# A change to a kernel

A Trainium2 kernel in Tile for eight cores. Each change is traced through the code before it is run; then its result is given, and at the end why.

## The inputs

From the reference program:

~~~python
D_MODEL = 1024
BATCH = 1
SEQ = 512
DEPTH = 1
NSA_HEADS = 8
NSA_KV_GROUPS = 2
NSA_HEAD_DIM = 64
CMP_LEN = 32
CMP_STRIDE = 16
CMP_HIDDEN = 256
SEL_BLOCK = 64
SEL_TOPK = 16
WINDOW = 512
MLA_HEADS = 8
MLA_NOPE = 64
MLA_ROPE = 32
MLA_V = 64
MLA_Q_RANK = 384
MLA_KV_RANK = 256
ROPE_THETA = 10000.0
D_FF = 4 * D_MODEL
Q_BLOCK = 128
EPS = 1e-6
FORCE_BONUS = 1000.0
NSA_HG = NSA_HEADS // NSA_KV_GROUPS
NSA_Q_DIM = NSA_HEADS * NSA_HEAD_DIM
NSA_KV_DIM = NSA_KV_GROUPS * NSA_HEAD_DIM
IN_SPLITS = (NSA_Q_DIM, NSA_KV_DIM, NSA_KV_DIM, NSA_KV_DIM, NSA_KV_DIM, NSA_KV_DIM, NSA_KV_DIM,
             3 * NSA_HEADS, MLA_Q_RANK, MLA_KV_RANK, MLA_ROPE, D_MODEL, D_MODEL)
IN_DIM = sum(IN_SPLITS)
kernel_name = 'hybrid_nsa_mla_gated_block'
_drawn_inputs = setup_float32
def setup_float32(seed: int = 0) -> dict:
    key = jax.random.key(0)
    ks = jax.random.split(key, 24)
    f32 = jnp.float32
    def nrm(k, shape, scale):
        return jax.random.normal(k, (DEPTH,) + shape, f32) * scale
    def gain(k, n):
        return 1.0 + 0.05 * jax.random.normal(k, (DEPTH, n), f32)
    dqk = MLA_NOPE + MLA_ROPE
    return {
        'x': jax.random.normal(ks[0], (BATCH, SEQ, D_MODEL), f32),
        'c': jax.random.normal(ks[1], (BATCH, D_MODEL), f32),
        'w_ada': nrm(ks[2], (D_MODEL, 6 * D_MODEL), 0.5 * D_MODEL ** -0.5),
        'b_ada': nrm(ks[3], (6 * D_MODEL,), 0.01),
        'g_mix': gain(ks[4], D_MODEL),
        'w_in': nrm(ks[5], (D_MODEL, IN_DIM), D_MODEL ** -0.5),
        'pe_ck': nrm(ks[6], (CMP_LEN, NSA_HEAD_DIM), 0.1),
        'w_ck1': nrm(ks[7], (CMP_LEN * NSA_HEAD_DIM, CMP_HIDDEN), (CMP_LEN * NSA_HEAD_DIM) ** -0.5),
        'w_ck2': nrm(ks[8], (CMP_HIDDEN, NSA_HEAD_DIM), CMP_HIDDEN ** -0.5),
        'pe_cv': nrm(ks[9], (CMP_LEN, NSA_HEAD_DIM), 0.1),
        'w_cv1': nrm(ks[10], (CMP_LEN * NSA_HEAD_DIM, CMP_HIDDEN), (CMP_LEN * NSA_HEAD_DIM) ** -0.5),
        'w_cv2': nrm(ks[11], (CMP_HIDDEN, NSA_HEAD_DIM), CMP_HIDDEN ** -0.5),
        'g_cq': gain(ks[12], MLA_Q_RANK),
        'w_uq': nrm(ks[13], (MLA_Q_RANK, MLA_HEADS * dqk), MLA_Q_RANK ** -0.5),
        'g_ckv': gain(ks[14], MLA_KV_RANK),
        'w_uk': nrm(ks[15], (MLA_KV_RANK, MLA_HEADS * MLA_NOPE), MLA_KV_RANK ** -0.5),
        'w_uv': nrm(ks[16], (MLA_KV_RANK, MLA_HEADS * MLA_V), MLA_KV_RANK ** -0.5),
        'w_o_nsa': nrm(ks[17], (NSA_Q_DIM, D_MODEL), NSA_Q_DIM ** -0.5),
        'w_o_mla': nrm(ks[18], (MLA_HEADS * MLA_V, D_MODEL), (MLA_HEADS * MLA_V) ** -0.5),
        'w_out': nrm(ks[19], (D_MODEL, D_MODEL), D_MODEL ** -0.5),
        'g_mlp': gain(ks[20], D_MODEL),
        'w_fc1': nrm(ks[21], (D_MODEL, D_FF), D_MODEL ** -0.5),
        'w_fc2': nrm(ks[22], (D_FF, D_MODEL), D_FF ** -0.5),
        'g_final': 1.0 + 0.05 * jax.random.normal(ks[23], (D_MODEL,), f32),
    }
def setup_float32(seed=0):
    import zlib
    import numpy as np
    out = dict(_drawn_inputs(seed))
    spreads = {}
    factors = {'b_ada': 3.367,
     'g_mix': 4.93,
     'pe_ck': 8.0,
     'w_ck1': 2.674,
     'pe_cv': 6.42,
     'g_cq': 8.0,
     'g_ckv': 8.0,
     'g_mlp': 3.844}
    for name, (base, spread) in spreads.items():
        noise = np.random.default_rng([zlib.crc32(name.encode()), seed]).standard_normal(out[name].shape)
        drawn = base * np.exp(spread * noise) if base else spread * noise
        out[name] = __import__('jax').numpy.asarray(drawn.astype(out[name].dtype))
    for name, factor in factors.items():
        out[name] = (out[name] * factor).astype(out[name].dtype)
    return out
def setup_inputs():
    return {k: jnp.asarray(v).astype(jnp.bfloat16) for k, v in setup_float32(0).items()}
~~~

## The kernel

This version passes the check below. Parts that the changes do not touch are left out, as marked.

~~~python
import numpy as np
from concourse import mybir, bass
RG = [list(range(8))]
ACT = mybir.ActivationFunctionType
ALU = mybir.AluOpType
AX = mybir.AxisListType
BF = mybir.dt.bfloat16
FH = mybir.dt.float16
F32 = mybir.dt.float32
EPS = 1e-6
BIG = 1e30
def input_shard_spec():
    a = ("core_a", "core_b", "hbm")
    b = ("core_b", "hbm")
    return {
        "c": (None, a),
        "w_ada": (None, a, None),
        "w_uq": (None, None, a),
        "w_uk": (None, None, a),
        "w_uv": (None, None, a),
        "w_ck1": (None, b, None),
        "w_cv1": (None, b, None),
# ... lines 23 to 30 left out
C_ONE, C_QM, C_SLOPE, C_VAL = 0, 8, 10, 11
NT = 12
H_MQ, H_BLK, H_FOLD, H_CE = 0, 128, 256, 320
NH = 352
# ... lines 35 to 37 left out
    core = np.zeros((8, 128, NT), np.float32)
# ... lines 39 to 64 left out
    return core, np.concatenate([h, c], 1).astype(f), w.astype(f), np.eye(128, dtype=f), j.astype(f)
def kernel(tc, ins, outs):
    nc = tc.nc
    V, A, P, T, SP = nc.vector, nc.scalar, nc.gpsimd, nc.tensor, nc.sync
# ... lines 69 to 77 left out
    with tc.sbuf_pool(name="sb", bufs=1) as sb, tc.sbuf_pool(name="rot", bufs=3) as rot, tc.psum_pool(name="ps", bufs=2) as ps:
        def S(shape, dt, name):
            return sb.tile(shape, dt, name=name)
        def PT(tag, shape=(128, 512), dt=F32):
            return ps.tile(list(shape), dt, tag=tag, name=tag)
# ... lines 83 to 86 left out
        x_sb = S([128, 4, 1024], BF, "x_sb")
        prm0 = S([64, 128], BF, "prm0")
        prm = S([48, 128], BF, "prm")
        core = S([128, NT], F32, "core")
# ... lines 91 to 93 left out
        jrow = S([1, 512], FH, "jrow")
        A.dma_start(out=adaw[:, 0:2048], in_=ins["w_ada"][0][:, 0:2048])
        A.dma_start(out=x_sb[:, 0], in_=x_tok[:, 0])
        SP.dma_start(out=i16[:], in_=i_t[:, :])
        SP.dma_start(out=ccol[:], in_=ins["c"][0].rearrange("(p o) -> p o", o=1))
        SP.dma_start(out=x_sb[:, 1], in_=x_tok[:, 1])
        SP.dma_start(out=x_sb[:, 2], in_=x_tok[:, 2])
        SP.dma_start(out=x_sb[:, 3], in_=x_tok[:, 3])
        for nm, lo, n in (("b_ada", 0, 48), ("g_mix", 48, 8), ("g_mlp", 56, 8)):
            P.dma_start(out=prm0[lo:lo + n, :], in_=ins[nm][0].rearrange("(c p) -> c p", p=128))
        AB = S([128, 8, 16], F32, "AB")
        AC = S([128, 8, 32], F32, "AC")
        L = S([128, 8, 512], FH, "L")
        LS = S([128, 8, 4], F32, "LS")
        KX = S([128, 2, 512], FH, "KX")
        VG = S([128, 8, 154], FH, "VG")
        HC = S([128, 8, 4, 31], FH, "HC")
        O = [S([128, 8, 256], BF, f"O{i}") for i in range(2)]
        Y = [S([128, 8, 256], BF, f"Y{i}") for i in range(2)]
        X2 = [S([128, 8, 256], BF, f"X2{i}") for i in range(2)]
        XS = S([128, 8, 4], F32, "XS")
        XF = S([128, 4, 128], BF, "XF")
        RS = [S([128, 8, 128], BF, f"RS{i}") for i in range(4)]
        OT = [S([128, 1024], BF, f"OT{i}") for i in range(4)]
        phalf = S([128, 8], F32, "phalf")
        V.memset(phalf[:], 0.5)
        epsc = S([128, 1], F32, "epsc")
        V.memset(epsc[:], EPS)
        mhalf = S([128, 8], F32, "mhalf")
# ... lines 123 to 133 left out
        with tc.collective(
            replica_groups=RG,
            shared_outs=[t[:] for t in (AB, AC, L, LS, KX, VG, HC, XS, XF, *O, *Y, *X2, *RS, *OT)],
            sems=24,
        ) as cc:
            sems = list(cc.sems)
            def exch(dst, src, repeat=None, rearrange=None, sizes=None):
                sm = sems.pop(0)
                inc = cc.remote_dma_broadcast_einops(dst, src, remote_sem=sm, repeat=repeat, rearrange=rearrange, sizes=sizes)
                cc.wait_inc(sm, inc, acquire=[dst])
            AG = "R p f -> S p R f"
            with tc.manual_schedule(engines={mybir.EngineType.PE, mybir.EngineType.Activation, mybir.EngineType.DVE, mybir.EngineType.SP}):
# ... lines 146 to 158 left out
                def warm(n, src):
                    wp = PT("m")
                    for i in range(n):
                        T.matmul(wp[:], lhsT=adaw[:, 0:128], rhs=src, start=True, stop=True)
# ... lines 163 to 183 left out
                def col(lo, n):
                    return win[:, :, bass.ds(lo, n)]
                def loads(gate, *pairs, eng=SP):
                    for o_, i_ in pairs:
                        d = eng.dma_start(out=o_, in_=i_)
                        tc.add_manual_dep(d.ins, gate.ins.name, mybir.DependencyInfo(mybir.DependencyClass.Sync, mybir.DependencyReason.DATA), reason="loads behind an exchange")
# ... lines 190 to 226 left out
                def sq_act(xi, acc_, n):
                    A.activation(out=xj[:, 0, 0:n], in_=xi, func=ACT.Square, accum_out=acc_)
                def sq_dve(xi, acc_, n):
                    V.scalar_tensor_tensor(out=xj[:, 1, 0:n], in0=xi, scalar=1.0, in1=xi, op0=ALU.mult, op1=ALU.mult, accum_out=acc_)
# ... lines 231 to 241 left out
                def diag_act(o_, sc):
                    A.activation(out=o_, in_=i16[:], func=ACT.Copy, scale=sc)
                def diag_dve(o_, sc):
                    V.tensor_scalar(out=o_, in0=i16[:], scalar1=sc, scalar2=None, op0=ALU.mult)
# ... lines 246 to 248 left out
                def make_h(k):
                    xp_ = PT("ab"[k % 2])
                    for tt in range(4):
                        T.matmul(xp_[:, tt * 128:(tt + 1) * 128], lhsT=x_sb[:, tt, k * 128:(k + 1) * 128], rhs=dx[:, tt], start=True, stop=True)
                    if k % 2 == 0:
                        V.tensor_scalar(out=hT[:, k], in0=xp_[:], scalar1=Amix[:, k:k + 1], scalar2=mod[:, k:k + 1], op0=ALU.mult, op1=ALU.add)
                    else:
                        A.activation(out=hT[:, k], in_=xp_[:], func=ACT.Identity, scale=Amix[:, k:k + 1], bias=mod[:, k:k + 1])
                def proj(pt, w):
                    return [lambda k=k: T.matmul(pt, lhsT=w(k), rhs=hT[:, k], start=(k == 0), stop=(k == 7)) for k in range(8)]
                def run(*lists):
                    n = max(len(l) for l in lists)
                    pos = [0] * len(lists)
                    for i in range(n):
                        for j, l in enumerate(lists):
                            while pos[j] < len(l) and pos[j] * n < (i + 1) * len(l):
                                l[pos[j]]()
                                pos[j] += 1
# ... lines 267 to 301 left out
                QZ = S([128, 512], FH, "QZ")
# ... lines 303 to 306 left out
                BJ = S([128, 512], F32, "BJ")
                A.activation(out=BJ[:], in_=bj[:], func=ACT.Copy, scale=core[:, C_SLOPE:C_SLOPE + 1])
                V.scalar_tensor_tensor(out=BJ[:, 384:512], in0=hc[:, H_MQ:H_MQ + 128], scalar=BIG, in1=BJ[:, 384:512], op0=ALU.mult, op1=ALU.add)
                BZ = S([128, 512], F32, "BZ")
# ... lines 311 to 322 left out
                VM = S([128, 4, 65], FH, "VM")
                P.memset(VM[:, :, 64:65], 1.0)
                VC = S([31, 65], FH, "VC")
                P.memset(VC[:, 64:65], 1.0)
                one24 = S([128, 3, 8], F32, "one24")
                for i in range(3):
                    P.tensor_copy(out=one24[:, i], in_=core[:, C_ONE:C_ONE + 8])
                pe16 = S([128, 8], FH, "pe16")
                V.tensor_copy(pe16[:], prmT[:, 64:72])
                zl = PT("c")
                run(proj(zl[:], lambda k: wl[:, k, :]))
                lat = S([128, 512], FH, "lat")
                sql = S([128, 512], BF, "sql")
                A.activation(out=sql[:], in_=zl[:], func=ACT.Square)
                A.activation(out=lat[:], in_=zl[:], func=ACT.Copy, scale=gvec[:, 0:1])
                ck2 = ins["w_ck2"][0].rearrange("(s p) d -> p s d", p=128)
                cv2 = ins["w_cv2"][0].rearrange("(s p) d -> p s d", p=128)
                def branch(q, k, v, nm, bias, dve_copies):
                    st = {}
                    nb = S([128, 4], F32, nm + "nb")
                    js, ps_, pt = {}, {}, {}
                    def smax(qt):
                        n = (qt + 1) * 128
                        s = PT("a")
                        T.matmul(s[:, 0:n], lhsT=q[:, qt * 128:n], rhs=k(0, n), start=True, stop=True)
                        j = js[qt] = rot.tile([128, 512], F32, tag="j", name="j", bufs=3)
                        V.tensor_tensor_reduce(out=j[:, 0:n], in0=s[:, 0:n], in1=bias[:, 384 - qt * 128:512], scale=1.0, scalar=3.0e38, op0=ALU.add, op1=ALU.min, accum_out=nb[:, qt:qt + 1])
                    def sexp(qt):
                        n = (qt + 1) * 128
                        p = ps_[qt] = rot.tile([128, 512], FH, tag="p", name="p", bufs=4)
                        A.activation(out=p[:, 0:n], in_=js[qt][:, 0:n], func=ACT.Exp, scale=-1.0, bias=nb[:, qt:qt + 1])
                    def turn(qt):
                        n = (qt + 1) * 128
                        tp = PT("b", dt=FH)
                        for kt in range(qt + 1):
                            T.transpose(tp[:, kt * 128:(kt + 1) * 128], ps_[qt][:, kt * 128:(kt + 1) * 128], i16[:])
                        t = pt[qt] = rot.tile([128, 512], FH, tag="pt", name="pt", bufs=5)
                        if qt in dve_copies:
                            V.tensor_copy(t[:, 0:n], tp[:, 0:n])
                        else:
                            A.activation(out=t[:, 0:n], in_=tp[:, 0:n], func=ACT.Copy)
                    def pv(qt):
                        if "o" not in st:
                            st["o"] = PT("c", (128, 4, 65))
                        for kt in range(qt + 1):
                            T.matmul(st["o"][:, qt], lhsT=pt[qt][:, kt * 128:(kt + 1) * 128], rhs=v(kt), start=(kt == 0), stop=(kt == qt))
                    def F(fn):
                        return [lambda i=i: fn(i) for i in range(4)]
                    return F(smax), F(sexp), F(turn), F(pv), st
                def vg(br):
                    return lambda kt: VG[:, bass.ds(pe_group + kt, 1), br * 65:br * 65 + 65].rearrange("p o d -> p (o d)")
                def norm(den, gcol, nm):
                    w = S([128, 4], F32, nm + "rw")
                    V.reciprocal(w[:], den)
                    if gcol is not None:
                        V.tensor_tensor(out=w[:], in0=w[:], in1=gate[:, :, gcol], op=ALU.mult)
                    return w
                def bc(w):
                    return w[:].unsqueeze(2).to_broadcast([128, 4, 64])
                QM = S([128, 512], FH, "QM")
                KM = S([128, 512], FH, "KM")
                o_tok = S([128, 4, 128], BF, "o_tok")
                acc = S([128, 4, 64], F32, "acc")
                gate = S([128, 4, 3], F32, "gate")
                s_max, s_exp, s_turn, s_pv, s_st = branch(QZ, lambda a, b: KX[:, 0, a:b], vg(0), "s", BJ, ())
                w_max, w_exp, w_turn, w_pv, w_st = branch(QZ, lambda a, b: KX[:, 1, a:b], vg(1), "w", BJ, ())
                m_max, m_exp, m_turn, m_pv, m_st = branch(QM, lambda a, b: KM[:, a:b], lambda kt: VM[:, kt], "m", BZ, (2, 3))
                zc = PT("c", (128, 248))
                zcm = [lambda k=k: T.matmul(zc[:], lhsT=wkc[:, k], rhs=hTf[:, bass.ds(pe_off + k * 512, 496)].rearrange("p (c e) -> p c e", e=16)[:, :, 0:8], start=(k == 0), stop=(k == 7)) for k in range(8)]
                s_max[0]()
                s_exp[0]()
                s_max[1]()
                zcm[0]()
# ... lines 396 to 408 left out
                lsum = S([128, 2, 4], F32, "lsum")
                V.tensor_reduce(out=lsum[:, 0], in_=LS[:, 0:3].rearrange("p r c -> p c r"), axis=AX.X, op=ALU.add)
                V.tensor_scalar(out=lsum[:, 0], in0=lsum[:, 0], scalar1=96.0 / 384, scalar2=96.0 * EPS, op0=ALU.mult, op1=ALU.add)
                V.tensor_reduce(out=lsum[:, 1], in_=LS[:, 3:5].rearrange("p r c -> p c r"), axis=AX.X, op=ALU.add)
# ... lines 413 to 451 left out
                gt24 = S([128, 4, 3, 8], F32, "gt24")
                V.tensor_tensor(out=gt24[:].rearrange("p t i h -> p t (i h)"), in0=VG[:, 0:4, 130:154], in1=one24[:].rearrange("p i h -> p (i h)").unsqueeze(1).to_broadcast([128, 4, 24]), op=ALU.mult)
                V.tensor_reduce(out=gate[:].rearrange("p t i -> p (t i)"), in_=gt24[:].rearrange("p t i h -> p (t i) h"), axis=AX.X, op=ALU.add)
                V.tensor_tensor(out=kab[64:128, :], in0=qk[64:128, :], in1=wt[64:128, 512:1024], op=ALU.mult)
                V.tensor_copy(uq[:, :, 96:112], uq[:, :, 80:96])
# ... lines 457 to 459 left out
                hpart = S([128, 4, 31], FH, "hpart")
                g_hid = V.tensor_tensor(out=hpart[:], in0=hidq[:, :, :, 0:31].rearrange("p k h c -> p (k h) c"), in1=hbias[:].unsqueeze(2).to_broadcast([128, 4, 31]), op=ALU.add)
                exch(HC[:], hpart[:], repeat="R p v f -> S p R v f")
                loads(
                    g_hid,
                    (adaw[:, 2048:4096], ins["w_ada"][0][:, 2048:4096]),
                    (adaw[:, 4096:6144], ins["w_ada"][0][:, 4096:6144]),
                    (wg[:, :, 0, :], col(pid * 128 + 1976, 128)),
                    (wg[:, :, 1, :], col(pid * 128 + 3000, 128)),
                    (xr[:], x_tok[:, :, bass.ds(pid * 128, 128)]),
                    (wo[0:64], ins["w_o_nsa"][0].rearrange("(s p) n -> p s n", p=64)),
                    (wo[64:128], ins["w_o_mla"][0].rearrange("(s p) n -> p s n", p=64)),
                    (wout[:], ins["w_out"][0].rearrange("(s p) n -> p s n", p=128)),
                    (w1[:, 0:2], w1v[:, 0:2]),
                    (w1[:, 2:4], w1v[:, 2:4]),
                    (w1[:, 4:6], w1v[:, 4:6]),
                    (w1[:, 6:8], w1v[:, 6:8]),
                )
                w_max[2]()
                w_exp[2]()
                rqp = PT("m")
                for tt in range(4):
                    T.matmul(rqp[:, tt * 128:(tt + 1) * 128], lhsT=rqk[:, 0, tt:tt + 1].to_broadcast([128, 128]), rhs=i16n[:], start=True, stop=True)
                tabq = S([128, 512], F32, "tabq")
                V.tensor_tensor(out=tabq[:], in0=rqp[:], in1=wt[:, 0:512], op=ALU.mult)
                qp, kp = PT("a"), PT("c")
                for s in range(3):
                    T.matmul(qp[:], lhsT=uq[:, s], rhs=L[:, s], start=(s == 0), stop=(s == 2))
                V.tensor_tensor(out=QM[:], in0=qp[:], in1=tabq[:], op=ALU.mult)
                rkp = PT("m")
                for tt in range(4):
                    T.matmul(rkp[0:64, tt * 128:(tt + 1) * 128], lhsT=rqk[:, 1, tt:tt + 1].to_broadcast([128, 64]), rhs=i16[:], start=True, stop=True)
                rkb = S([64, 512], F32, "rkb")
                A.activation(out=rkb[:], in_=rkp[0:64, :], func=ACT.Copy)
                for s in range(2):
                    T.matmul(kp[0:64, :], lhsT=ukv[:, s, 0:64], rhs=L[:, 3 + s], start=(s == 0), stop=(s == 1))
                V.tensor_tensor(out=KM[0:64, :], in0=kp[0:64, :], in1=rkb[:], op=ALU.mult)
                krf = PT("c")
                T.matmul(krf[64:128, :], lhsT=hc[64:128, H_FOLD:H_FOLD + 64], rhs=kab[64:128, :], start=True, stop=True)
                A.activation(out=KM[64:128, :], in_=krf[64:128, :], func=ACT.Copy)
                w_max[3]()
                w_exp[3]()
                w_turn[0]()
                w_turn[1]()
                vp = PT("m", (128, 4, 64))
                for tt in range(4):
                    for s in range(2):
                        T.matmul(vp[:, tt], lhsT=L[:, 3 + s, tt * 128:(tt + 1) * 128], rhs=ukv[:, s, 64:128], start=(s == 0), stop=(s == 1))
                V.tensor_tensor(out=VM[:, :, 0:64], in0=vp[:], in1=rqk[:, 1].unsqueeze(2).to_broadcast([128, 4, 64]), op=ALU.mult)
                m_max[0]()
                m_exp[0]()
                m_max[1]()
                m_exp[1]()
                run(s_pv)
                w_turn[2]()
                hsum = PT("m", (128, 4, 31))
                for i in range(4):
                    T.matmul(hsum[:].rearrange("p v c -> p (v c)"), lhsT=i16[:], rhs=HC[:, bass.ds(pe_group + i, 1)].rearrange("p o v c -> p (o v c)"), start=(i == 0), stop=(i == 3))
                hth = S([128, 4, 31], F32, "hth")
                A.activation(out=hth[:], in_=hsum[:], func=ACT.Tanh, scale=0.5)
                m_max[2]()
                w_turn[3]()
                hid = S([128, 4, 31], FH, "hid")
                V.scalar_tensor_tensor(out=hid[:], in0=hth[:], scalar=1.0, in1=hsum[:], op0=ALU.add, op1=ALU.mult)
                m_exp[2]()
                m_max[3]()
                m_turn[0]()
                ckp = PT("m", (128, 2, 64))
                for h2 in range(2):
                    T.matmul(ckp[:, 0, 0:31], lhsT=w2c[:, 0, h2], rhs=hid[:, h2], start=(h2 == 0), stop=(h2 == 1))
                for h2 in range(2):
                    T.matmul(ckp[0:31, 1, :], lhsT=hid[:, 2 + h2], rhs=w2c[:, 1, h2, 0:64], start=(h2 == 0), stop=(h2 == 1))
                KC = S([128, 31], FH, "KC")
                V.tensor_scalar(out=KC[:], in0=ckp[:, 0, 0:31], scalar1=0.5, scalar2=None, op0=ALU.mult)
                V.tensor_scalar(out=VC[:, 0:64], in0=ckp[0:31, 1, :], scalar1=0.5, scalar2=None, op0=ALU.mult)
                A.activation(out=gate[:], in_=gate[:], func=ACT.Tanh, scale=0.5)
                m_exp[3]()
                run(w_pv)
                m_turn[1]()
                cs = PT("m", (128, 4, 31))
                for qt in range(4):
                    T.matmul(cs[:, qt], lhsT=QZ[:, qt * 128:(qt + 1) * 128], rhs=KC[:], start=True, stop=True)
                csm = S([128, 4, 31], F32, "csm")
                V.tensor_tensor(out=csm[:], in0=cs[:], in1=cmb[:], op=ALU.add)
                cnb = S([128, 4], F32, "cnb")
                V.tensor_reduce(out=cnb[:], in_=csm[:], axis=AX.X, op=ALU.min)
                V.tensor_tensor(out=csm[:], in0=cnb[:].unsqueeze(2).to_broadcast([128, 4, 31]), in1=csm[:], op=ALU.subtract)
                V.tensor_scalar(out=gate[:], in0=gate[:], scalar1=0.5, scalar2=0.5, op0=ALU.mult, op1=ALU.add)
                m_turn[2]()
                cp = S([128, 4, 31], FH, "cp")
                A.activation(out=cp[:], in_=csm[:], func=ACT.Exp)
                sw = norm(s_st["o"][:, :, 64], 1, "s")
                V.tensor_tensor(out=acc[:], in0=s_st["o"][:, :, 0:64], in1=bc(sw), op=ALU.mult)
                m_turn[3]()
                ctp = PT("m", (31, 512))
                for qt in range(4):
                    T.matmul(ctp[:, qt * 128:(qt + 1) * 128], lhsT=cp[:, qt], rhs=i16[:], start=True, stop=True)
                cpt = S([31, 512], FH, "cpt")
                A.activation(out=cpt[:], in_=ctp[:], func=ACT.Copy)
                ww = norm(w_st["o"][:, :, 64], 2, "w")
                tmp = S([128, 4, 64], F32, "tmp")
                V.tensor_tensor(out=tmp[:], in0=w_st["o"][:, :, 0:64], in1=bc(ww), op=ALU.mult)
                V.tensor_tensor(out=acc[:], in0=acc[:], in1=tmp[:], op=ALU.add)
                zg0 = PT("a")
                pg0 = proj(zg0[:], lambda k: wg[:, k, 0])
                run(m_pv)
                pg0[0]()
                co = PT("a", (128, 4, 65))
                for qt in range(4):
                    T.matmul(co[:, qt], lhsT=cpt[:, qt * 128:(qt + 1) * 128], rhs=VC[:], start=True, stop=True)
                cw = norm(co[:, :, 64], 0, "c")
                V.tensor_tensor(out=cw[:, 0:1], in0=cw[:, 0:1], in1=core[:, C_VAL:C_VAL + 1], op=ALU.mult)
                tmc = S([128, 4, 64], F32, "tmc")
                V.tensor_tensor(out=tmc[:], in0=co[:, :, 0:64], in1=bc(cw), op=ALU.mult)
                V.tensor_tensor(out=o_tok[:, :, 0:64], in0=acc[:], in1=tmc[:], op=ALU.add)
                mw = norm(m_st["o"][:, :, 64], None, "m")
                for hf in range(2):
                    V.tensor_tensor(out=o_tok[:, 2 * hf:2 * hf + 2, 64:128], in0=m_st["o"][:, 2 * hf:2 * hf + 2, 0:64], in1=mw[:, 2 * hf:2 * hf + 2].unsqueeze(2).to_broadcast([128, 2, 64]), op=ALU.mult)
                pg0[1]()
                pg0[2]()
                pg0[3]()
                adap2 = PT("m", (128, 32))
                for b in range(32):
                    T.matmul(adap2[:, b:b + 1], lhsT=adaw[:, (b + 16) * 128:(b + 17) * 128], rhs=ccol[:], start=True, stop=True)
                ac_mine = S([128, 32], F32, "ac_mine")
                A.activation(out=ac_mine[:], in_=adap2[:], func=ACT.Copy)
                exch(AC[:], ac_mine[:], repeat=AG)
                pg0[4]()
                pg0[5]()
                for hf in range(2):
                    otp = PT("m", (128, 256), BF)
                    for t2 in range(2):
                        T.transpose(otp[:, t2 * 128:(t2 + 1) * 128], o_tok[:, 2 * hf + t2], ib[:])
                    om = S([128, 256], BF, f"om{hf}")
                    if hf == 0:
# ... lines 595 to 599 left out
                for tt in range(4):
                    T.transpose(xrp[:, tt * 128:(tt + 1) * 128], xr[:, tt], ib[:])
                pg0[6]()
                pg0[7]()
                zg1 = PT("b")
                run(proj(zg1[:], lambda k: wg[:, k, 1]))
                xrT = S([128, 512], BF, "xrT")
                A.activation(out=xrT[:], in_=xrp[:], func=ACT.Copy)
                A.activation(out=tg[:, 0], in_=zg0[:], func=ACT.Tanh, scale=0.5)
                A.activation(out=tg[:, 1], in_=zg1[:], func=ACT.Tanh, scale=0.5)
                A.activation(out=expd[:], in_=phalf[:, 0:1], func=ACT.Sqrt)
                loads(
                    g_o,
                    (w2[:, 0:1], w2v[:, 0:1]),
                    (w2[:, 1:2], w2v[:, 1:2]),
                    (w2[:, 2:3], w2v[:, 2:3]),
                )
                V.tensor_reduce(out=mod[:, 16:48], in_=AC[:].rearrange("p r c -> p c r"), axis=AX.X, op=ALU.add)
                V.tensor_tensor(out=mod[:, 16:48], in0=mod[:, 16:48], in1=prmT[:, 16:48], op=ALU.add)
                modh = S([128, 24], FH, "modh")
                V.tensor_copy(modh[:], mod[:, 24:48])
                gta = S([128, 1], F32, "gta")
                gj = S([128, 8], F32, "gj")
                V.scalar_tensor_tensor(out=gj[:], in0=mod[:, 16:24], scalar=0.5, in1=core[:, C_ONE:C_ONE + 8], op0=ALU.mult, op1=ALU.mult, accum_out=gta[:])
                Amlp = S([128, 8], F32, "Amlp")
                V.scalar_tensor_tensor(out=Amlp[:], in0=mod[:, 32:40], scalar=1.0, in1=prmT[:, 56:64], op0=ALU.add, op1=ALU.mult)
                Aown = S([128, 1], F32, "Aown")
                V.scalar_tensor_tensor(out=gj[:], in0=Amlp[:], scalar=1.0, in1=core[:, C_ONE:C_ONE + 8], op0=ALU.mult, op1=ALU.mult, accum_out=Aown[:])
                gtaA = S([128, 1], F32, "gtaA")
                V.tensor_tensor(out=gtaA[:], in0=gta[:], in1=Aown[:], op=ALU.mult)
                gfw = S([128, 8, 16], F32, "gfw")
                V.tensor_copy(gfw[:], prmT[:, 104:112].unsqueeze(2).to_broadcast([128, 8, 16]))
                xrA = BJ
                V.tensor_scalar(out=xrA[:], in0=xrT[:], scalar1=Aown[:, 0:1], scalar2=None, op0=ALU.mult)
# ... lines 634 to 636 left out
                for hf in range(2):
# ... lines 638 to 641 left out
                    t1 = rot.tile([128, 256], FH, tag="t1", name="t1", bufs=2)
                    t2 = rot.tile([128, 256], FH, tag="t2", name="t2", bufs=2)
                    V.scalar_tensor_tensor(out=t1[:], in0=tg[:, 0, hs[hf]], scalar=1.0, in1=pa[:], op0=ALU.add, op1=ALU.mult)
                    V.scalar_tensor_tensor(out=t2[:], in0=tg[:, 1, hs[hf]], scalar=1.0, in1=pb[:], op0=ALU.add, op1=ALU.mult)
                    g_y = V.tensor_tensor(out=y_mine[:, hs[hf]], in0=t1[:], in1=t2[:], op=ALU.add)
                    exch(Y[hf][:], y_mine[:, hs[hf]], repeat=AG)
                gtr = S([128, 1024], FH, "gtr")
                for i in range(2):
                    gtp = PT("c")
                    for k in range(4):
                        T.matmul(gtp[:, k * 128:(k + 1) * 128], lhsT=modh[:, 16 + 4 * i + k:17 + 4 * i + k].to_broadcast([128, 128]), rhs=i16[:], start=True, stop=True)
                    A.activation(out=gtr[:, 512 * i:512 * i + 512], in_=gtp[:], func=ACT.Copy)
                gF = S([128, 128], F32, "gF")
                gfp = PT("m", (128, 128))
                T.matmul(gfp[:], lhsT=gfw[:].rearrange("p c a -> p (c a)"), rhs=i32[:], start=True, stop=True)
                A.activation(out=gF[:], in_=gfp[:], func=ACT.Copy)
                loads(
                    g_y,
                    (w2[:, 3:4], w2v[:, 3:4]),
                )
                bcp = PT("m", (128, 4))
                for m in range(4):
                    for k in range(8):
                        T.matmul(bcp[:, m:m + 1], lhsT=w1[:, k, m * 128:(m + 1) * 128], rhs=modh[:, k:k + 1], start=(k == 0), stop=(k == 7))
                bcol = S([128, 4], F32, "bcol")
                A.activation(out=bcol[:], in_=bcp[:], func=ACT.Copy)
# ... lines 668 to 671 left out
                for hf in range(2):
                    xp = PT("a", (128, 256))
                    for s in range(8):
                        T.matmul(xp[:], lhsT=wout[:, s], rhs=Y[hf][:, s], start=(s == 0), stop=(s == 7))
                    V.scalar_tensor_tensor(out=x2s[:, hs[hf]], in0=xp[:], scalar=gtaA[:, 0:1], in1=xrA[:, hs[hf]], op0=ALU.mult, op1=ALU.add)
                    exch(X2[hf][:], x2s[:, hs[hf]], repeat=AG)
                    V.scalar_tensor_tensor(out=x2_mine[:, hs[hf]], in0=xp[:], scalar=gta[:, 0:1], in1=xrT[:, hs[hf]], op0=ALU.mult, op1=ALU.add)
                    A.activation(out=sq2[:, hs[hf]], in_=x2_mine[:, hs[hf]], func=ACT.Square)
                warm(4, hT[:, 0])
# ... lines 681 to 683 left out
                V.tensor_copy(xs_mine[:], sp2[:])
                exch(XS[:], xs_mine[:], repeat=AG)
                xtp2 = PT("m", (128, 4, 128), BF)
                for tt in range(4):
                    T.transpose(xtp2[:, tt], x2_mine[:, tt * 128:(tt + 1) * 128], ib[:])
                xf_mine = S([128, 4, 128], BF, "xf_mine")
                V.tensor_copy(xf_mine[:], xtp2[:])
                exch(XF[:], xf_mine[:], rearrange="R (S a) t e -> S (R a) t e")
                f = S([128, 4, 512], BF, "f")
                ms2 = S([128, 4], F32, "ms2")
                std2 = S([128, 4], FH, "std2")
                sbc = S([128, 512], F32, "sbc")
                rinv = S([128, 4], F32, "rinv")
                def stats():
                    V.tensor_reduce(out=ms2[:], in_=XS[:].rearrange("p r c -> p c r"), axis=AX.X, op=ALU.add)
                    V.tensor_scalar(out=ms2[:], in0=ms2[:], scalar1=1.0 / 1024, scalar2=EPS, op0=ALU.mult, op1=ALU.add)
                    A.activation(out=std2[:], in_=ms2[:], func=ACT.Sqrt)
                    srp = PT("m")
                    for tt in range(4):
                        T.matmul(srp[:, tt * 128:(tt + 1) * 128], lhsT=std2[:, tt:tt + 1].to_broadcast([128, 128]), rhs=i16[:], start=True, stop=True)
                    A.activation(out=sbc[:], in_=srp[:], func=ACT.Copy)
                    V.reciprocal(rinv[:], ms2[:])
                def fc1_main(hf, m, u):
                    for k in range(8):
                        T.matmul(u[:, hs[hf]], lhsT=w1[:, k, m * 128:(m + 1) * 128], rhs=X2[hf][:, k], start=(k == 0 and hf == 0), stop=(k == 7 and hf == 1), skip_group_check=True)
                def fc1_end(m, u):
                    uv = rot.tile([128, 512], F32, tag="j", name="j", bufs=3)
                    V.scalar_tensor_tensor(out=uv[:], in0=sbc[:], scalar=bcol[:, m:m + 1], in1=u[:], op0=ALU.mult, op1=ALU.add)
                    if m < 3:
                        ur = rot.tile([128, 512], BF, tag="ur", name="ur", bufs=2)
                        A.activation(out=ur[:], in_=uv[:], func=ACT.Relu)
                        A.activation(out=f[:, m], in_=ur[:], func=ACT.Square)
                    else:
                        V.scalar_tensor_tensor(out=f[:, m], in0=uv[:], scalar=0.0, in1=uv[:], op0=ALU.max, op1=ALU.mult)
                parts = {}
                def fc2_mm(tt, h2, fp, ms):
                    for m in ms:
                        T.matmul(fp[:], lhsT=f[:, m, tt * 128:(tt + 1) * 128], rhs=w2[:, m, h2 * 512:(h2 + 1) * 512], start=(m == 0), stop=(m == 3))
                def fc2_close(tt, h2, fp):
                    if h2 == 0:
                        parts[tt] = rot.tile([128, 1024], BF, tag="part", name="part", bufs=4)
                    part = parts[tt]
                    V.scalar_tensor_tensor(out=part[:, h2 * 512:(h2 + 1) * 512], in0=fp[:], scalar=rinv[:, tt:tt + 1], in1=gtr[:, h2 * 512:(h2 + 1) * 512], op0=ALU.mult, op1=ALU.mult)
                    if tt == 3:
                        exch(RS[tt][64 * h2:64 * h2 + 64], part[:, h2 * 512:(h2 + 1) * 512], rearrange="R (S a) (c e) -> S (c a) R e", sizes=dict(e=128, a=16))
                    elif h2 == 1:
                        exch(RS[tt][:], part[:], rearrange="R (S a) (c e) -> S (c a) R e", sizes=dict(e=128, a=16))
                def fc2(tt, h2):
                    fp = PT("cm"[tt % 2])
                    fc2_mm(tt, h2, fp, range(4))
                    fc2_close(tt, h2, fp)
                sms, s3s = {}, {}
                def final_sum(tt):
                    sm = PT("ab"[tt % 2], (128, 128))
                    T.matmul(sm[:], lhsT=ib[:], rhs=XF[:, tt], start=True, stop=False)
                    for r in range(8):
                        T.matmul(sm[:], lhsT=ib[:], rhs=RS[tt][:, r], start=False, stop=(r == 7))
                    j3 = rot.tile([128, 128], F32, tag="j3", name="j3")
                    s3 = rot.tile([128, 1], F32, tag="s3", name="s3", bufs=4)
                    A.activation(out=j3[:], in_=sm[:], func=ACT.Square, accum_out=s3[:])
                    sms[tt], s3s[tt] = sm, s3
                def final_out(tt):
                    s3p = PT("ba"[tt % 2], (128, 1))
                    T.matmul(s3p[:], lhsT=blk[:], rhs=s3s[tt][:], start=True, stop=True)
                    r3 = rot.tile([128, 1], F32, tag="r3", name="r3")
                    A.activation(out=r3[:], in_=s3p[:], func=ACT.Sqrt, scale=1.0 / 1024, bias=epsc[:, 0:1])
                    V.reciprocal(r3[:], r3[:])
                    xo = rot.tile([128, 128], BF, tag="xo", name="xo", bufs=4)
                    V.scalar_tensor_tensor(out=xo[:], in0=sms[tt][:], scalar=r3[:, 0:1], in1=gF[:], op0=ALU.mult, op1=ALU.mult)
                    exch(OT[tt][:], xo[:], repeat="R (c a) e -> S (R a) (c e)", sizes=dict(a=16))
                    SP.dma_start(out=out[tt * 128:(tt + 1) * 128, :], in_=OT[tt][:])
# ... lines 755 to 786 left out
~~~

## The check

Each version is built for the chip and then run in the instruction-level simulator with its race detector on. The run must end, and the outputs must be finite and agree with the reference within bounds. A version can fail by a data race, a semaphore race, a deadlock, NaN or inf, wrong values, a read of memory that it has not written, or a refusal by the build. The simulator fills memory that was never written with NaN and refuses most reads of bytes that still belong to an earlier tile. Tile gives a tile its slot at its first write; tiles of one tag take their slots in the order in which the code first writes them, while other ready work may be reordered; a deadlock over slots is found when the kernel is built. The race detector takes semaphore waits and drains, with what follows from them, as order. Queue order serves between TensorE's matmuls and transposes, except in the row-tile case below; on another engine it does not order a compute instruction's write after an earlier compute instruction's read, whatever the distance. It also counts as data races, when nothing orders them, two engines on one PSUM bank and 32-partition quadrant, reads included; two matmuls from different row tiles of one tiling mode into one bank and quadrant; and two Pool instructions in which different Q7 cores both read or both write the same 16 partitions, the cores being counted from each operand's start partition. A wait on an engine's compute instruction covers its earlier compute instructions. Most reads of SBUF or PSUM bytes last written under another tensor's name are refused, padding included.

## Change 1, to the kernel above

~~~diff
--- before.py
+++ after.py
@@ -113,7 +113,7 @@
         X2 = [S([128, 8, 256], BF, f"X2{i}") for i in range(2)]
         XS = S([128, 8, 4], F32, "XS")
         XF = S([128, 4, 128], BF, "XF")
-        RS = [S([128, 8, 128], BF, f"RS{i}") for i in range(4)]
+        RS = [x_sb[:, i].rearrange("p (r e) -> p r e", e=128) for i in range(4)]
         OT = [S([128, 1024], BF, f"OT{i}") for i in range(4)]
         phalf = S([128, 8], F32, "phalf")
         V.memset(phalf[:], 0.5)
@@ -345,7 +345,7 @@
                         n = (qt + 1) * 128
                         s = PT("a")
                         T.matmul(s[:, 0:n], lhsT=q[:, qt * 128:n], rhs=k(0, n), start=True, stop=True)
-                        j = js[qt] = rot.tile([128, 512], F32, tag="j", name="j", bufs=3)
+                        j = js[qt] = rot.tile([128, 512], F32, tag="j", name="j", bufs=4)
                         V.tensor_tensor_reduce(out=j[:, 0:n], in0=s[:, 0:n], in1=bias[:, 384 - qt * 128:512], scale=1.0, scalar=3.0e38, op0=ALU.add, op1=ALU.min, accum_out=nb[:, qt:qt + 1])
                     def sexp(qt):
                         n = (qt + 1) * 128
@@ -356,7 +356,7 @@
                         tp = PT("b", dt=FH)
                         for kt in range(qt + 1):
                             T.transpose(tp[:, kt * 128:(kt + 1) * 128], ps_[qt][:, kt * 128:(kt + 1) * 128], i16[:])
-                        t = pt[qt] = rot.tile([128, 512], FH, tag="pt", name="pt", bufs=5)
+                        t = pt[qt] = rot.tile([128, 512], FH, tag="pt", name="pt", bufs=9)
                         if qt in dve_copies:
                             V.tensor_copy(t[:, 0:n], tp[:, 0:n])
                         else:
@@ -374,9 +374,11 @@
                 def norm(den, gcol, nm):
                     w = S([128, 4], F32, nm + "rw")
                     V.reciprocal(w[:], den)
-                    if gcol is not None:
-                        V.tensor_tensor(out=w[:], in0=w[:], in1=gate[:, :, gcol], op=ALU.mult)
+                    V.tensor_tensor(out=w[:], in0=w[:], in1=gate[:, :, gcol], op=ALU.mult)
                     return w
+                def add_branch(o, w, dst):
+                    for qt in range(4):
+                        V.scalar_tensor_tensor(out=dst[:, qt, 0:64], in0=o[:, qt, 0:64], scalar=w[:, qt:qt + 1], in1=acc[:, qt], op0=ALU.mult, op1=ALU.add)
                 def bc(w):
                     return w[:].unsqueeze(2).to_broadcast([128, 4, 64])
                 QM = S([128, 512], FH, "QM")
@@ -386,7 +388,7 @@
                 gate = S([128, 4, 3], F32, "gate")
                 s_max, s_exp, s_turn, s_pv, s_st = branch(QZ, lambda a, b: KX[:, 0, a:b], vg(0), "s", BJ, ())
                 w_max, w_exp, w_turn, w_pv, w_st = branch(QZ, lambda a, b: KX[:, 1, a:b], vg(1), "w", BJ, ())
-                m_max, m_exp, m_turn, m_pv, m_st = branch(QM, lambda a, b: KM[:, a:b], lambda kt: VM[:, kt], "m", BZ, (2, 3))
+                m_max, m_exp, m_turn, m_pv, m_st = branch(QM, lambda a, b: KM[:, a:b], lambda kt: VM[:, kt], "m", BZ, ())
                 zc = PT("c", (128, 248))
                 zcm = [lambda k=k: T.matmul(zc[:], lhsT=wkc[:, k], rhs=hTf[:, bass.ds(pe_off + k * 512, 496)].rearrange("p (c e) -> p c e", e=16)[:, :, 0:8], start=(k == 0), stop=(k == 7)) for k in range(8)]
                 s_max[0]()
@@ -469,7 +471,6 @@
                     (xr[:], x_tok[:, :, bass.ds(pid * 128, 128)]),
                     (wo[0:64], ins["w_o_nsa"][0].rearrange("(s p) n -> p s n", p=64)),
                     (wo[64:128], ins["w_o_mla"][0].rearrange("(s p) n -> p s n", p=64)),
-                    (wout[:], ins["w_out"][0].rearrange("(s p) n -> p s n", p=128)),
                     (w1[:, 0:2], w1v[:, 0:2]),
                     (w1[:, 2:4], w1v[:, 2:4]),
                     (w1[:, 4:6], w1v[:, 4:6]),
@@ -497,33 +498,37 @@
                 krf = PT("c")
                 T.matmul(krf[64:128, :], lhsT=hc[64:128, H_FOLD:H_FOLD + 64], rhs=kab[64:128, :], start=True, stop=True)
                 A.activation(out=KM[64:128, :], in_=krf[64:128, :], func=ACT.Copy)
+                A.activation(out=gate[:], in_=gate[:], func=ACT.Tanh, scale=0.5)
                 w_max[3]()
                 w_exp[3]()
+                V.tensor_scalar(out=gate[:], in0=gate[:], scalar1=0.5, scalar2=0.5, op0=ALU.mult, op1=ALU.add)
+                V.tensor_tensor(out=gate[:, 0, 0:1], in0=gate[:, 0, 0:1], in1=core[:, C_VAL:C_VAL + 1], op=ALU.mult)
                 w_turn[0]()
                 w_turn[1]()
                 vp = PT("m", (128, 4, 64))
                 for tt in range(4):
                     for s in range(2):
                         T.matmul(vp[:, tt], lhsT=L[:, 3 + s, tt * 128:(tt + 1) * 128], rhs=ukv[:, s, 64:128], start=(s == 0), stop=(s == 1))
-                V.tensor_tensor(out=VM[:, :, 0:64], in0=vp[:], in1=rqk[:, 1].unsqueeze(2).to_broadcast([128, 4, 64]), op=ALU.mult)
                 m_max[0]()
+                m_max[1]()
                 m_exp[0]()
-                m_max[1]()
+                m_max[2]()
+                w_turn[2]()
                 m_exp[1]()
-                run(s_pv)
-                w_turn[2]()
+                m_max[3]()
                 hsum = PT("m", (128, 4, 31))
                 for i in range(4):
                     T.matmul(hsum[:].rearrange("p v c -> p (v c)"), lhsT=i16[:], rhs=HC[:, bass.ds(pe_group + i, 1)].rearrange("p o v c -> p (o v c)"), start=(i == 0), stop=(i == 3))
                 hth = S([128, 4, 31], F32, "hth")
                 A.activation(out=hth[:], in_=hsum[:], func=ACT.Tanh, scale=0.5)
-                m_max[2]()
+                m_exp[2]()
                 w_turn[3]()
+                run(s_pv)
+                V.tensor_tensor(out=VM[:, :, 0:64], in0=vp[:], in1=rqk[:, 1].unsqueeze(2).to_broadcast([128, 4, 64]), op=ALU.mult)
                 hid = S([128, 4, 31], FH, "hid")
                 V.scalar_tensor_tensor(out=hid[:], in0=hth[:], scalar=1.0, in1=hsum[:], op0=ALU.add, op1=ALU.mult)
-                m_exp[2]()
-                m_max[3]()
                 m_turn[0]()
+                m_exp[3]()
                 ckp = PT("m", (128, 2, 64))
                 for h2 in range(2):
                     T.matmul(ckp[:, 0, 0:31], lhsT=w2c[:, 0, h2], rhs=hid[:, h2], start=(h2 == 0), stop=(h2 == 1))
@@ -532,10 +537,10 @@
                 KC = S([128, 31], FH, "KC")
                 V.tensor_scalar(out=KC[:], in0=ckp[:, 0, 0:31], scalar1=0.5, scalar2=None, op0=ALU.mult)
                 V.tensor_scalar(out=VC[:, 0:64], in0=ckp[0:31, 1, :], scalar1=0.5, scalar2=None, op0=ALU.mult)
-                A.activation(out=gate[:], in_=gate[:], func=ACT.Tanh, scale=0.5)
-                m_exp[3]()
-                run(w_pv)
+                sw = norm(s_st["o"][:, :, 64], 1, "s")
+                V.tensor_tensor(out=acc[:], in0=s_st["o"][:, :, 0:64], in1=bc(sw), op=ALU.mult)
                 m_turn[1]()
+                m_turn[2]()
                 cs = PT("m", (128, 4, 31))
                 for qt in range(4):
                     T.matmul(cs[:, qt], lhsT=QZ[:, qt * 128:(qt + 1) * 128], rhs=KC[:], start=True, stop=True)
@@ -544,39 +549,32 @@
                 cnb = S([128, 4], F32, "cnb")
                 V.tensor_reduce(out=cnb[:], in_=csm[:], axis=AX.X, op=ALU.min)
                 V.tensor_tensor(out=csm[:], in0=cnb[:].unsqueeze(2).to_broadcast([128, 4, 31]), in1=csm[:], op=ALU.subtract)
-                V.tensor_scalar(out=gate[:], in0=gate[:], scalar1=0.5, scalar2=0.5, op0=ALU.mult, op1=ALU.add)
-                m_turn[2]()
+                run(w_pv)
+                zg0 = PT("a")
+                pg0 = proj(zg0[:], lambda k: wg[:, k, 0])
+                pg0[0]()
                 cp = S([128, 4, 31], FH, "cp")
                 A.activation(out=cp[:], in_=csm[:], func=ACT.Exp)
-                sw = norm(s_st["o"][:, :, 64], 1, "s")
-                V.tensor_tensor(out=acc[:], in0=s_st["o"][:, :, 0:64], in1=bc(sw), op=ALU.mult)
                 m_turn[3]()
+                pg0[1]()
                 ctp = PT("m", (31, 512))
                 for qt in range(4):
                     T.matmul(ctp[:, qt * 128:(qt + 1) * 128], lhsT=cp[:, qt], rhs=i16[:], start=True, stop=True)
                 cpt = S([31, 512], FH, "cpt")
                 A.activation(out=cpt[:], in_=ctp[:], func=ACT.Copy)
                 ww = norm(w_st["o"][:, :, 64], 2, "w")
-                tmp = S([128, 4, 64], F32, "tmp")
-                V.tensor_tensor(out=tmp[:], in0=w_st["o"][:, :, 0:64], in1=bc(ww), op=ALU.mult)
-                V.tensor_tensor(out=acc[:], in0=acc[:], in1=tmp[:], op=ALU.add)
-                zg0 = PT("a")
-                pg0 = proj(zg0[:], lambda k: wg[:, k, 0])
+                add_branch(w_st["o"], ww, acc)
+                pg0[2]()
                 run(m_pv)
-                pg0[0]()
                 co = PT("a", (128, 4, 65))
                 for qt in range(4):
                     T.matmul(co[:, qt], lhsT=cpt[:, qt * 128:(qt + 1) * 128], rhs=VC[:], start=True, stop=True)
                 cw = norm(co[:, :, 64], 0, "c")
-                V.tensor_tensor(out=cw[:, 0:1], in0=cw[:, 0:1], in1=core[:, C_VAL:C_VAL + 1], op=ALU.mult)
-                tmc = S([128, 4, 64], F32, "tmc")
-                V.tensor_tensor(out=tmc[:], in0=co[:, :, 0:64], in1=bc(cw), op=ALU.mult)
-                V.tensor_tensor(out=o_tok[:, :, 0:64], in0=acc[:], in1=tmc[:], op=ALU.add)
-                mw = norm(m_st["o"][:, :, 64], None, "m")
+                add_branch(co, cw, o_tok)
+                mw = S([128, 4], F32, "mrw")
+                V.reciprocal(mw[:], m_st["o"][:, :, 64])
                 for hf in range(2):
                     V.tensor_tensor(out=o_tok[:, 2 * hf:2 * hf + 2, 64:128], in0=m_st["o"][:, 2 * hf:2 * hf + 2, 0:64], in1=mw[:, 2 * hf:2 * hf + 2].unsqueeze(2).to_broadcast([128, 2, 64]), op=ALU.mult)
-                pg0[1]()
-                pg0[2]()
                 pg0[3]()
                 adap2 = PT("m", (128, 32))
                 for b in range(32):
@@ -610,9 +608,8 @@
                 A.activation(out=expd[:], in_=phalf[:, 0:1], func=ACT.Sqrt)
                 loads(
                     g_o,
+                    (wout[:], ins["w_out"][0].rearrange("(s p) n -> p s n", p=128)),
                     (w2[:, 0:1], w2v[:, 0:1]),
-                    (w2[:, 1:2], w2v[:, 1:2]),
-                    (w2[:, 2:3], w2v[:, 2:3]),
                 )
                 V.tensor_reduce(out=mod[:, 16:48], in_=AC[:].rearrange("p r c -> p c r"), axis=AX.X, op=ALU.add)
                 V.tensor_tensor(out=mod[:, 16:48], in0=mod[:, 16:48], in1=prmT[:, 16:48], op=ALU.add)
@@ -655,10 +652,6 @@
                 gfp = PT("m", (128, 128))
                 T.matmul(gfp[:], lhsT=gfw[:].rearrange("p c a -> p (c a)"), rhs=i32[:], start=True, stop=True)
                 A.activation(out=gF[:], in_=gfp[:], func=ACT.Copy)
-                loads(
-                    g_y,
-                    (w2[:, 3:4], w2v[:, 3:4]),
-                )
                 bcp = PT("m", (128, 4))
                 for m in range(4):
                     for k in range(8):
@@ -687,8 +680,14 @@
                 for tt in range(4):
                     T.transpose(xtp2[:, tt], x2_mine[:, tt * 128:(tt + 1) * 128], ib[:])
                 xf_mine = S([128, 4, 128], BF, "xf_mine")
-                V.tensor_copy(xf_mine[:], xtp2[:])
+                g_xf = V.tensor_copy(xf_mine[:], xtp2[:])
                 exch(XF[:], xf_mine[:], rearrange="R (S a) t e -> S (R a) t e")
+                loads(
+                    g_xf,
+                    (w2[:, 1:2], w2v[:, 1:2]),
+                    (w2[:, 2:3], w2v[:, 2:3]),
+                    (w2[:, 3:4], w2v[:, 3:4]),
+                )
                 f = S([128, 4, 512], BF, "f")
                 ms2 = S([128, 4], F32, "ms2")
                 std2 = S([128, 4], FH, "std2")
@@ -707,7 +706,7 @@
                     for k in range(8):
                         T.matmul(u[:, hs[hf]], lhsT=w1[:, k, m * 128:(m + 1) * 128], rhs=X2[hf][:, k], start=(k == 0 and hf == 0), stop=(k == 7 and hf == 1), skip_group_check=True)
                 def fc1_end(m, u):
-                    uv = rot.tile([128, 512], F32, tag="j", name="j", bufs=3)
+                    uv = rot.tile([128, 512], F32, tag="j", name="j", bufs=4)
                     V.scalar_tensor_tensor(out=uv[:], in0=sbc[:], scalar=bcol[:, m:m + 1], in1=u[:], op0=ALU.mult, op1=ALU.add)
                     if m < 3:
                         ur = rot.tile([128, 512], BF, tag="ur", name="ur", bufs=2)
~~~

### Trace

1. The diff, hunk by hunk.
- `RS` stops being four tiles and becomes four views of `x_sb[:, i]`, each [128, 8, 128] BF. They stay in `shared_outs`.
- Tag `j` goes from 3 to 4 bufs in `smax` and `fc1_end`. Tag `pt` goes from 5 to 9.
- `norm` loses its None case. `add_branch` is new, and `tmp`, `tmc` go.
- The `m` branch sends all its `turn` copies to ScalarE.
- The `wout` load moves behind `g_o`. `w2[:, 1:4]` moves behind `g_xf`.
- The gate's Tanh and scaling move up, and `C_VAL` now multiplies `gate[:, 0, 0:1]`.
- `m_max`, `m_exp`, `w_turn`, `s_pv`, `w_pv`, `VM`, `sw`, `acc` and `pg0` are reordered. PSUM tags a, b, c, m are touched.

2. Shape of the `RS` views. `x_sb` is [128, 4, 1024] BF, so `x_sb[:, i]` is [128, 1024], and `"p (r e) -> p r e", e=128` gives [128, 8, 128]. Dim 0 remains the partition. `RS[tt][64 * h2:64 * h2 + 64]` slices partitions, `RS[tt][:, r]` is [128, 128], and `t[:]` is an ordinary slice of an AP. Same shape and dtype as before.

3. Can a remote write land in `x_sb` while this core still reads it? The printed readers are in `make_h`: `lhsT=x_sb[:, tt, ...]`. Take sender j and receiver i. Core j sends `part` only after `fc2_close`, which reads `fp`, made from `f`. `f` needs `fc1_main`, which reads `X2[hf][:, k]` for all eight k, slot i included. Core i sent that slot from `x2s`, which needs `Y` and therefore `hT`-derived data, made by i's PE matmuls on `x_sb`.
Every i therefore finishes `make_h` before its X2 send, and j waits for that send through `cc.wait_inc(sm, inc, acquire=[dst])`. PE matmuls complete in program order, as the Trainium skill's TensorE page states, so the eight `make_h` rounds are all covered. The square statistics (`sq_act`, `sq_dve`) feed `dx`, which those matmuls read. Their place in the chain is partly in left-out lines.

4. Does the input DMA into `x_sb` meet the remote write? `x_sb[:, 0..3]` is loaded by ACT and SP DMAs. The matmuls wait for those loads, so the loads come before the chain of step 3. Reads in `final_sum` use the same tensor, so there is no change of name. Whether `tc.collective` accepts four views of one tile among its `shared_outs` is not decided by any printed line. Remote writes target the same offsets on all cores. The semaphore list is unchanged: `exch` is called as often as before.

5. Do any printed lines use `x_sb` late under its old meaning? `xr` is its own load from `x_tok`, and `xrT` comes from `xr`. The residual in `final_sum` is `XF`. None of the printed late lines reads tokens from `x_sb`.

6. Tag `p`, 4 bufs. `w_exp[3]` is followed by `w_turn[0]`, `w_turn[1]`. `m_exp[0]` takes w0's slot (turned) and `m_exp[1]` w1's (turned). `m_exp[2]` takes w2's, and `w_turn[2]` stands before `m_exp[1]`. `m_exp[3]` takes w3's, and `w_turn[3]` stands before `s_pv`. Each slot's last reader precedes its new writer in program order, so no cycle.

7. Tag `j`, 4 bufs. By `m_max[0]`, w0..w3 have all been through `w_exp`. m0..m3 take the four slots. `m_exp[0]` precedes `m_max[2]`, but no slot is needed twice in this stretch. Both printed users say `bufs=4`.

8. Tag `pt`, 9 bufs. s0..s3 and w0..w3 make 8 while `s_pv` is put off. `run(s_pv)` precedes `m_turn[0]` (9th). `m_turn[1]`, `[2]`, `[3]` (10th to 12th) reuse s0, s1, s2, already read by `s_pv`. With 5 slots the new order would have stuck; 9 is enough.

9. Tag a, two banks. Order: m0, m1, m2, m3, `zg0`, `co`. m2 needs m0's read by VectorE, which is queued earlier. `zg0` takes m2's bank and `co` m3's, both read by then. `zg0` stays open to `pg0[7]`, and no third tile of tag a is printed before `co`. The calls run 0, 1, 2, then 3, 4, 5, 6, 7, so start and stop fall right.

10. Tag c. Order: `kp`, `krf`, s_o, w_o, m_o. s_o takes `kp`'s bank, read by `KM[0:64]`; w_o takes `krf`'s, read by ScalarE. m_o takes s_o's bank: its readers `sw` and the `acc` multiply stand before `m_turn[1]`, long before `run(m_pv)`. The next c tile needs w_o, read by `ww` and `add_branch`, which are before `m_pv`.

11. Tag m. Order: `rqp`, `rkp`, `vp`, `hsum`, `ckp`, `cs`, `ctp`, `adap2`. `vp` now stays open past `hsum`: two banks, both filled. `ckp` needs `vp`'s bank; the `VM` multiply stands before it. `cs` needs `hsum`'s; `hid` stands before it too. `hth` on ScalarE and `hid` on VectorE both read `hsum`, but `hid` needs `hth`, so they are ordered. `VM` is written before `m_pv`.

12. Tag b. `w_turn[2]`, `w_turn[3]`, `m_turn[0..3]` each end in a ScalarE copy queued right behind the transposes; the third tile waits for the first copy, which depends only on earlier work. Every wait in steps 6 to 12 points backward in program order, so the in-order queues cannot circle.

13. Gate. `gate` comes from a `tensor_reduce` before `w_max[2]`. Then Tanh, then 0.5x+0.5, then `gate[:, 0, 0:1]` times `C_VAL`. `gate` is [128, 4, 3], so index 0, 0 is query tile 0 and compressed branch 0. Formerly `cw[:, 0:1]` was tile 0 of that branch. The product is the same up to fp32 rounding. `sw` and `ww` use columns 1 and 2, untouched.

14. `add_branch`. `in0` is PSUM [128, 64], `in1` SBUF `acc[:, qt]`, the scalar an fp32 [128, 1]: one PSUM tensor input only, as the Trainium skill's PSUM page requires. For w, output and `in1` are the same elements, matched one to one. For `co` it writes BF `o_tok[:, qt, 0:64]`. qt 0..3 covers all tiles. `acc` is first written by the s branch. `mw` gets its own reciprocal, so no `gcol` of None reaches `norm`.

15. Loads. `wout` is queued on SP behind `g_o` and read after `Y`; its matmul waits for the DMA. `w2[:, 1:4]` is queued behind `g_xf`, now a name bound to the copy, before any `fc2`. The tiles are whole and each slice is loaded once. SP's later output DMAs wait on nothing that needs an SP instruction behind them.

16. Space. RS frees 8 KiB and `tmp`, `tmc` 2 KiB; `j` adds 2 KiB and `pt` 4 KiB. The use falls by about 4 KiB.

17. Weighing. No fault was found. The riskiest access is the remote write into `x_sb`; `fc1_main`'s read of all eight `X2` slots closes it. What remains is the collective's handling of views, and unseen readers of `x_sb`. The version is expected to pass.

Verdict before the run: it passes the check (chance of passing: 77 in 100).

### Result

The version passed the check.

## Why change 1 passed

A near version deadlocked:

~~~text
concourse.bass_interp.DeadlockException: Deadlock detected!
Tile pt_614 (needed by I-615, InstActivation from kernel.py::363) is waiting for a slot of tag 'pt' (without tag= or offset=, a tile's tag is its name) of pool 'rot' (bufs=5); all of that tag's slots are held by pt_478, pt_490, pt_532, pt_541, pt_609.
Tile j_649 (needed by I-650, InstCustomDveAnt from kernel.py::349) is waiting for a slot of tag 'j' (without tag= or offset=, a tile's tag is its name) of pool 'rot' (bufs=3); all of that tag's slots are held by j_627, j_631, j_637.
[cut]
~~~

From that version to this one (the hunks that bear on the fault; 3 others are left out):

~~~diff
--- before.py
+++ after.py
@@ -346,5 +346,5 @@
                         s = PT("a")
                         T.matmul(s[:, 0:n], lhsT=q[:, qt * 128:n], rhs=k(0, n), start=True, stop=True)
-                        j = js[qt] = rot.tile([128, 512], F32, tag="j", name="j", bufs=3)
+                        j = js[qt] = rot.tile([128, 512], F32, tag="j", name="j", bufs=4)
                         V.tensor_tensor_reduce(out=j[:, 0:n], in0=s[:, 0:n], in1=bias[:, 384 - qt * 128:512], scale=1.0, scalar=3.0e38, op0=ALU.add, op1=ALU.min, accum_out=nb[:, qt:qt + 1])
                     def sexp(qt):
@@ -357,5 +357,5 @@
                         for kt in range(qt + 1):
                             T.transpose(tp[:, kt * 128:(kt + 1) * 128], ps_[qt][:, kt * 128:(kt + 1) * 128], i16[:])
-                        t = pt[qt] = rot.tile([128, 512], FH, tag="pt", name="pt", bufs=5)
+                        t = pt[qt] = rot.tile([128, 512], FH, tag="pt", name="pt", bufs=9)
                         if qt in dve_copies:
                             V.tensor_copy(t[:, 0:n], tp[:, 0:n])
~~~

The easiest place to break was the slots of tag `pt`. `run(s_pv)` now comes after `w_turn[3]()`, so four s tiles and four w tiles are live before any is released. `bufs=9` on `pt` keeps this right: `m_turn[0]` takes the ninth slot, and `m_turn[1]` to `m_turn[3]` reuse slots that `s_pv` has read.

The near version kept `bufs=5`. Its message shows pt_614, needed by I-615 (InstActivation), waiting for a slot with five `pt` tiles held. Likely these are the four s tiles and w0, and pt_614 is w1, since the message names no branch. The copy in `w_turn[1]` then waits for `s_pv[0]`. On TensorE that stands behind the transposes of `w_turn[3]`, which need the PSUM bank of tag `b` that the blocked copy still has to read. The circle closes.

The three held `j` tiles are likely m0, m1 and m2. j_649 (m3) needs `m_exp[0]`, which is queued on ScalarE behind the blocked copy, so that line looks like a consequence. Whether `j` with `bufs=3` would pass beside nine `pt` slots was not run.

The kernel before the change survived five slots because its `run(s_pv)` came ahead of `w_turn[2]()`. The rule that a tile waits for a free slot of its tag comes from the message.

The trace in hindsight. The forecast was right. Step 8 decided it: eight tiles before `s_pv`, nine slots, and "With 5 slots the new order would have stuck", which the near version's run bears out. Steps 6 to 12 close the other slot waits, and step 12's forward-wait test fits the cycle. Step 17 named the `x_sb` write as riskiest rather than the slots that step 8 had closed. Step 8 rested on the unprinted `s_turn` calls, step 3 partly on the unprinted `make_h` calls and square statistics, and step 5 on printed lines only. The result settles the doubt of steps 4 and 17: the collective accepts the four views, and no unseen reader of `x_sb` fails the check. The chip itself was not run.

To carry over. When a change moves the reader that frees a rotating tag's tiles later in the code, count the tiles first written before that reader, and check whether the engine running it must first pass something behind the blocked writer.
